# A change to a kernel

A Trainium2 kernel in raw Bass. Each change is traced through the code before it is run; then its result is given, and at the end why.

## The inputs

From the reference program:

~~~python
D_MODEL = 2048
BATCH = 1
SEQ = 256
DEPTH = 1
MIX_WIDTH = D_MODEL
POOL_WIDTH = MIX_WIDTH // 2
POOL_WINDOWS = (2, 4, 8, 16)
POOL_GROUP = POOL_WIDTH // len(POOL_WINDOWS)
ATTN_WIDTH = MIX_WIDTH - POOL_WIDTH
HEAD_DIM = 128
N_HEADS = ATTN_WIDTH // HEAD_DIM
DILATED_PATTERNS = ((128, 1), (512, 4), (2048, 16))
MAX_WINDOW = max(w for w, _ in DILATED_PATTERNS)
Q_BLOCK = 128
IN_WIDTH = POOL_WIDTH + 3 * ATTN_WIDTH
D_FF = 4 * D_MODEL
NORM_EPS = 1e-6
N_MEM = 256
D_MIX = D_MODEL
D_DELTA = D_MIX // 2
D_CONV = D_MIX - D_DELTA
DN_HEADS = 8
DN_HEAD_DIM = D_DELTA // DN_HEADS
DN_CONV_W = 4
DN_CHUNK = 64
CF_CONV_W = 31
XA_HEADS = 4
XA_HEAD_DIM = D_MODEL // XA_HEADS
D_FF_2 = 4 * D_MODEL
EPS = 1e-6
D_IN = 4 * D_DELTA + 2 * DN_HEADS + 2 * D_CONV
_drawn_inputs = setup_inputs
def setup_inputs(seed=0):
    out = dict(first_inputs(seed))
    for name, value in second_inputs(seed + 1).items():
        if name != "x":
            out[name + "_2"] = value
    return out
def setup_inputs(seed=0):
    import zlib
    import numpy as np
    out = dict(_drawn_inputs(seed))
    spreads = {}
    factors = {'norm_mix_g_2': 3.596,
     'dn_norm_g_2': 8.0,
     'cf_dw_b_2': 3.221,
     'cf_ln_g_2': 20.3,
     'cf_ln_b_2': 23.556,
     'norm_xa_g_2': 8.0,
     'norm_mem_g_2': 8.0,
     'norm_mlp_g_2': 12.62,
     'norm_final_g_2': 22.649}
    for name, (base, spread) in spreads.items():
        noise = np.random.default_rng([zlib.crc32(name.encode()), seed]).standard_normal(out[name].shape)
        drawn = base * np.exp(spread * noise) if base else spread * noise
        out[name] = __import__('jax').numpy.asarray(drawn.astype(out[name].dtype))
    for name, factor in factors.items():
        out[name] = (out[name] * factor).astype(out[name].dtype)
    return out
~~~

## The kernel

This version passes the check below. Parts that the changes do not touch are left out, as marked.

~~~python
from contextlib import ExitStack
import numpy as np
import concourse.bass as bass
from concourse import mybir
F32 = mybir.dt.float32
F32R = mybir.dt.float32r
ACT = mybir.ActivationFunctionType
ALU = mybir.AluOpType
AX_X = mybir.AxisListType.X
P = 128
T = 256
TT = T // P
# ... lines 13 to 18 left out
COLS = 1024
BANK = 512
STEP = 2
# ... lines 22 to 24 left out
SIDE = 32
HEADS = 8
HD = 128
CHUNK = 64
# ... lines 29 to 34 left out
XHD = D // XHEADS
# ... lines 36 to 38 left out
LEVELS = 6
# ... lines 40 to 68 left out
class Own:
    def __init__(self, eng, sem):
        self.eng, self.sem, self.n = eng, sem, 0
    def mark(self, ins):
        self.n += 1
        ins.then_inc(self.sem, 1)
    def wait(self):
        self.eng.wait_ge(self.sem, self.n)
def build(nc, x, mem, vectors, squares, alibi, pool_avg, w_in, pool_w, pool_scale, w_out, w_up, w_down,
          final_g, w_in2, a_log, dt_bias, w_out2, wq, wk, wv, wo, w1, w2, final_g2, out):
    ctx = ExitStack()
    with ctx:
# ... lines 81 to 85 left out
        def at(name, shape, where, dtype=F32):
            return nc.alloc_sbuf_tensor_at(name, shape, dtype, offset=base + int(where * KB))
# ... lines 88 to 93 left out
        SQ = at("squares", [P, 11, P], 112)
# ... lines 95 to 103 left out
        IDENT, TRI, SAME, NEGMASK, ONES = (SQ[:, n, :] for n in range(5))
# ... lines 105 to 150 left out
        def slot(n):
            return A0 + 8 * n
        def rows_at(name, n):
            return at(name, [P, TT, COLS], slot(n))[:]
        def units_at(name, n):
            return at(name, [P, U16, P], slot(n))
        U16 = TT * HEADS
        QTOK, KTOK, VTOK, ZTOK = rows_at("q_tok", 0), rows_at("k_tok", 1), rows_at("v_tok", 2), rows_at("z_tok", 9)
        GA, GBT = rows_at("glu_a", 8), rows_at("glu_gate", 5)
        CIN = at("conv_in", [P, HEADS, CONV - 1 + T], slot(3))
        COUT = at("conv_out", [P, HEADS, T], slot(4) + 1)
# ... lines 162 to 170 stand in the diff
        LT = units_at("lower_t", 5)
        ATT = units_at("attn_t", 4)
        XT = units_at("inverse_t", 3)
        PAIRS = HEADS
        XP = at("inverse", [P, PAIRS, P], slot(0))
        XM = at("inverse_half", [P, PAIRS, P], slot(0) + 4)
        WL = at("level_product", [P, PAIRS, P], slot(7))
        XN = at("inverse_half_t", [P, PAIRS, P], slot(7) + 4)
        OFF_DIAGONAL = at("level_masks", [P, LEVELS - 2, P], slot(10) + 4)
        KBG = at("k_beta_decayed", [P, TT, HEADS, HD], slot(0))
        U = at("u", [P, TT, HEADS, HD], slot(5))
# ... lines 182 to 224 left out
        ps = ctx.enter_context(nc.psum_tensor("ps", [P, 8, BANK], F32))
# ... lines 226 to 233 left out
        gates_landed = sem("gates_landed")
# ... lines 235 to 319 left out
        diag_ready = sem("diag_ready")
        qk2_turned = sem("qk2_turned")
        qk2_ready = sem("qk2_ready")
        rows_ready = sem("rows_ready")
        decsub_ready = sem("decsub_ready")
        decay_ready = sem("decay_ready")
        gram_done = sem("gram_done")
        gram_ready = sem("gram_ready")
# ... lines 328 to 330 left out
        w_done = sem("w_done")
        wl_ready = sem("wl_ready")
        xw_done = sem("xw_done")
        inv_done = sem("inv_done")
        inv_a = sem("inv_a")
# ... lines 336 to 397 left out
        ALL, FIRST, SECOND = (0, 1, 2, 3), (0, 1), (2, 3)
        BY_POOL = {(H_MLP, 1): SECOND, (H_IN2, 1): SECOND, (H_XQ, 1): SECOND, (H_MLP2, 1): SECOND, "cq": SECOND, "ck": SECOND, "cv": SECOND,
# ... lines 400 to 445 left out
        def move(eng, name, tokens, landed, before):
# ... lines 447 to 458 left out
            for i in tokens:
                for g in range(P // SIDE):
                    if name in ("bq", "bv"):
                        eng.dma_start(rs[g * SIDE:(g + 1) * SIDE, i].rearrange("p t h c -> p (t h c)"),
                                      rt[i * SIDE:(i + 1) * SIDE, g].rearrange("p t h c -> p (t h c)")).then_inc(landed, 16)
                    else:
                        eng.dma_start(rs[g * SIDE:(g + 1) * SIDE, :, i].rearrange("p t m r -> p t (m r)"),
                                      rt[i * SIDE:(i + 1) * SIDE, :, g * T:(g + 1) * T]).then_inc(landed, 16)
        def move_by_sp(eng, name):
            tokens = [i for i in ALL if i not in BY_POOL.get(name, ())]
            move(eng, name, tokens, hidden_landed, moved(name)[0] - 64 * len(tokens))
        def move_by_pool(eng, name):
            tokens = BY_POOL[name]
# ... lines 472 to 484 left out
            return VEC[:, 1, k:k + 1]
        def dw_tap(j, c):
            k = j * HEADS + c
# ... lines 488 to 493 stand in the diff
            sp.dma_start(SQ[:, 0, :], squares[:, 0, :]).then_inc(gains_landed, 16)
            sp.dma_start(VEC_RAW[:, 0, :], vectors[0]).then_inc(gains_landed, 16)
            def load(s, src):
# ... lines 497 to 504 left out
            def load_x(n, first, end):
                cols = slice(first * P, end * P)
                sp.dma_start(X[:, :, cols], x.rearrange("(t p) d -> p t d", p=P)[:, :, cols]).then_inc(x_landed[n], 16)
            def load_mlp(m, s0, p_m, h, up, down):
                rows = down.rearrange("(h s j p) n -> h s p j n", h=2, j=STEP, p=P)
# ... lines 510 to 552 left out
            sp.dma_start(OFF_DIAGONAL[:], squares[:, 11:, :]).then_inc(sq_landed, 16)
# ... lines 554 to 575 left out
        def _(pool):
# ... lines 577 to 582 left out
            pool.dma_start(alog[:], a_log.partition_broadcast(P)).then_inc(gates_landed, 16)
            pool.dma_start(dtb[:], dt_bias.partition_broadcast(P)).then_inc(gates_landed, 16)
            pool.memset(minus_ones[:], -1.0).then_inc(halves_ready, 1)
            def root(n, width, power=None, times=None):
                cols = slice(TT * n, TT * n + TT)
# ... lines 588 to 616 left out
            pool.dma_start(out.rearrange("(t p) d -> p t d", p=P), X[:]).then_inc(parked, 16)
            pool.wait_ge(parked, 16)
            pool.dma_start(MEM[:], mem.rearrange("(t p) d -> p t d", p=P)).then_inc(mem_landed, 16)
            move_by_pool(pool, "ck")
# ... lines 621 to 626 stand in the diff
            for n in range(2):
                own.mark(pool.tensor_tensor(l2r[:, n, :], l2[:, n, :], halves[:, 0:U16], ALU.pow))
            own.wait()
# ... lines 630 to 637 stand in the diff
            pool.wait_ge(turned, TURNED[H_MEM] + KT // 2)
            pool.memset(CIN31[:, :, 0:DW - 1], 0.0).then_inc(pad31_ready, 1)
            pool.wait_ge(uw_done, 2)
            pool.wait_ge(exps_ready, 1)
            for n in range(1, T // CHUNK - 1):
                pool.wait_ge(state_ready, n)
                pool.tensor_tensor(SD[:], ST[:], egl[:, n, :].unsqueeze(2).broadcast_to([P, HEADS, HD]), ALU.mult).then_inc(sd_ready, 1)
            pool.wait_ge(osq_ready, 1)
            own.mark(pool.tensor_scalar(osum[:], osum[:], 1.0 / HD, EPS, ALU.mult, ALU.add))
            own.wait()
            pool.tensor_tensor(orst[:], osum[:], halves[:, 0:U16], ALU.pow).then_inc(orst_ready, 1)
# ... lines 649 to 666 left out
            for t in range(TT):
                col = slice(TT * N_F2 + t, TT * N_F2 + t + 1)
                part = ss_part[:, t:t + 1]
# ... lines 670 to 678 left out
        def _(pe):
            def gains_turn():
                pe.wait_ge(gains_landed, 32)
                pe.transpose(ps[:, 0, 0:P], VEC_RAW[:, 0, :], IDENT).then_inc(vec_turned, 1)
# ... lines 683 to 845 left out
            def turn_probs(h):
# ... lines 847 to 852 left out
                pe.transpose(ps[:, 2 + s, T:NS], S1[:, s, T:NS], IDENT).then_inc(probs_turned, 1)
# ... lines 854 to 906 left out
            mlp(0, S_MLP, P_MLP, H_MLP)
            def turn_back(src, group, done):
                for t in range(TT):
# ... lines 910 to 918 stand in the diff
                    stationary(H_IN2)
                    pe.wait_ge(ba_split, 2)
                    for f in range(KT):
# ... lines 922 to 927 left out
                elif (k, j) == (PS - 1, 0):
                    pe.wait_ge(ba_columns, 1)
                    for t in range(TT):
                        last = pe.transpose(ps[:, 5, 2 * t * NBA:2 * (t + 1) * NBA], BAT[0:2 * NBA, t * P:(t + 1) * P], IDENT[0:2 * NBA, 0:2 * NBA])
                    last.then_inc(ba_turned, 1)
            def during_k(k, j):
                if (k, j) == (5, 0):
# ... lines 935 to 938 left out
                    pe.matmul(ps[:, 0, 0:U16], TRI, G16, start=True, stop=True)
                    pe.matmul(ps[:, 0, 16:16 + U16], SAME, G16, start=True, stop=True)
                    for n in range(T // CHUNK):
                        r = CHUNK * (n % 2)
                        last = pe.matmul(ps[:, n % 2, 32 + n // 2 * HEADS:32 + (n // 2 + 1) * HEADS], ONES[r:r + CHUNK, :],
                                         gate[r:r + CHUNK, n // 2, :], start=True, stop=True)
                    last.then_inc(gate_summed, 1)
            def during_v(k, j):
                if (k, j) == (2, 0):
                    left(P_IN2 + 1)
                    pe.transpose(ps[0:U16, 4, 0:P], gcs[:].rearrange("p t h -> p (t h)"), IDENT).then_inc(rows_ready, 1)
            def during_z(k, j):
                if (k, j) == (1, 0):
                    left(P_IN2 + 2)
                    pe.wait_ge(silu_ready, 2)
# ... lines 954 to 962 stand in the diff
                if k == 2:
                    left(P_IN2 + 3)
                    pe.wait_ge(qn_ready, 1)
                    turn_rows(lambda h, t: QTOK[:, t, h * HD:(h + 1) * HD], 1, qk2_turned)
                elif k == 3:
                    pe.wait_ge(qk2_ready, 1)
                    pe.wait_ge(kn_ready, 1)
                    turn_rows(lambda h, t: KTOK[:, t, h * HD:(h + 1) * HD], 1, qk2_turned)
                elif k == 4:
# ... lines 972 to 1003 stand in the diff
                if k == 4:
                    pe.wait_ge(ht_lo, KT * (H_MEM + 1))
                    pe.wait_ge(v_ready, 1)
                    for u in range(U16):
                        t, h = u // HEADS, u % HEADS
                        last = pe.matmul(ps[:, 4 + u // 4, (u % 4) * P:(u % 4 + 1) * P], XT[:, u, :], VTOK[:, t, h * HD:(h + 1) * HD], start=True, stop=True)
                    last.then_inc(uw_done, 1)
                elif k == 5:
                    pe.wait_ge(uw_ready, 1)
                    pe.wait_ge(kbg_ready, 1)
                    for h in range(HEADS):
                        for t in range(TT):
                            last = pe.matmul(ps[:, 4 + h // 2, (h % 2) * T + t * P:(h % 2) * T + (t + 1) * P],
                                             KBG[:, t, h, :], XT[:, t * HEADS + h, :], start=True, stop=True)
                    last.then_inc(uw_done, 1)
            def during_wk1(k, j):
# ... lines 1020 to 1023 left out
                rows = slice(r, r + CHUNK)
                if k == 0:
                    return
                if k % 2 == 0:
# ... lines 1028 to 1032 left out
                    for h in range(HEADS):
                        tokens = slice(t * P + r, t * P + r + CHUNK)
                        pe.matmul(ps[rows, 4 + h // 4, (h % 4) * P:(h % 4 + 1) * P], WT[:, h, tokens], ST[:, h, :], start=True, stop=True)
                        last = pe.matmul(ps[other, 6 + h // 4, (h % 4) * P:(h % 4 + 1) * P], QT2[:, h, tokens], ST[:, h, :], start=True, stop=True)
                    last.then_inc(ws_done, 1)
                else:
# ... lines 1039 to 1043 left out
                        pe.wait_ge(qs_ready, (1, 3, 4)[n - 1])
                    if n + 1 < T // CHUNK:
                        for h in range(HEADS):
                            last = pe.matmul(ps[:, 4 + h // 4, (h % 4) * P:(h % 4 + 1) * P], KTOK[rows, t, h * HD:(h + 1) * HD], U[rows, t, h, :], start=True, stop=True)
# ... lines 1048 to 1054 stand in the diff
                    left(P_KV + 2)
                    pe.wait_ge(o_final, TT)
                    turn8(lambda k, t: O[:, t, k, :], 0, 1)
            def during_out0(k, j):
# ... lines 1059 to 1081 left out
            pe.wait_ge(diag_ready, 1)
# ... lines 1083 to 1087 left out
            pe.wait_ge(inv_a, 2)
# ... lines 1089 to 1162 left out
        def _(act):
            own = Own(act, act_own)
            def split_next(s):
# ... lines 1166 to 1171 left out
                act.activation(WHI[:, s % NSPLIT], RAW[:, s % NRAW], ACT.Copy).then_inc(hi_ready, 1)
# ... lines 1173 to 1177 left out
            def split_tiles(h, g, first, end, group):
                for k in range(first, end):
                    act.wait_ge(turned, TURNED[h] + k // 2 + 1)
                    v = ps[:, 4 * group + (k % 8) // 2, (k % 2) * T:(k % 2 + 1) * T]
                    if g is None:
                        act.activation(HHI[:, k, :], v, ACT.Copy).then_inc(ht_hi, 1)
                    else:
                        act.activation(HHI[:, k, :], v, ACT.Copy, scale=gain(g(k))).then_inc(ht_hi, 1)
            def split_blocks(h, g0, half):
                wait_landed(act, (h, half))
                for m in range(KT // 2):
                    k = KT // 2 * half + m
                    act.activation(HHI[:, k, :].rearrange("p (j r) -> p j r", r=SIDE),
                                   blocks_of((h, half))[1][:, :, :, m, :].rearrange("p t i r -> p (t i) r"), ACT.Copy, scale=gain(g0 + k)).then_inc(ht_hi, 1)
            def left(s_end, p, t, dst, func=ACT.Copy, norm=None):
# ... lines 1193 to 1197 left out
                scale = 1.0
                if norm is not None:
                    act.wait_ge(rstd_ready, norm + 1)
                    scale = rstd_of(norm, t)
                act.activation(dst, ps[:, g:g + 2, :].rearrange("p b n -> p (b n)"), func, scale=scale).then_inc((out0, out1)[t], 1)
# ... lines 1203 to 1205 left out
            def mlp(m, s_m, p_m, norm, h, g_of):
                for half in range(2):
                    s0, p0, q0 = s_m + half * HALF_STEPS, p_m + half * HALF_PASSES, 8 * m + 4 * half
                    def hidden_hi(p):
                        act.wait_ge(hidden_squared, q0 + p + 1)
                        for t in range(TT):
                            act.activation(AHI[:, 8 * p:8 * p + 8, t * P:(t + 1) * P].rearrange("p m (i r) -> p m i r", r=SIDE),
                                           RS[:, t].rearrange("p i m r -> p m i r"), ACT.Copy).then_inc(at_hi, 1)
# ... lines 1214 to 1235 left out
            def turned_probs(h):
# ... lines 1237 to 1240 left out
                act.activation(PT1[:, s, :], ps[:, 2 + s, 0:NS], ACT.Copy).then_inc(pt_ready, 1)
# ... lines 1242 to 1247 left out
            act.activation(WHI[:, 0, 0], RAW[:, 0, 0], ACT.Copy).then_inc(first_hi, 1)
            act.wait_ge(raw_landed[0], 16)
            act.activation(WHI[:, 0, 1], RAW[:, 0, 1], ACT.Copy).then_inc(hi_ready, 1)
            split_tiles(H_IN, lambda k: G_IN + k, STEP, 2 * STEP, 1)
            for n in range(4):
                for k in range(PS):
# ... lines 1254 to 1264 left out
                    elif n in (1, 2) and k == 5:
                        wait_landed(act, ("aq", "ak")[n - 1])
                        act.activation((QT, KTT)[n - 1][:].rearrange("p h (j r) -> p h j r", r=SIDE),
                                       RS_U[:].rearrange("p t i m r -> p m (t i) r"), ACT.Copy).then_inc((qt_ready, kt_ready)[n - 1], 1)
# ... lines 1269 to 1283 left out
            for n in range(2):
                for k in range(PS):
                    if n > 0 or k >= AHEAD:
                        split_next(S_OUT + n * PS + k)
                    if (n, k) == (0, 2):
                        act.wait_ge(pooled, 1)
                        act.activation(DT[:].rearrange("p h t -> p (h t)"), ps[:, 4:8, :].rearrange("p b n -> p (b n)"), ACT.Copy).then_inc(pooled_ready, 1)
# ... lines 1291 to 1302 left out
            act.activation(BAW[:, :, 0:NBA], BARAW[:], ACT.Copy).then_inc(ba_split, 1)
            flat_low = ps[:, 0:4, :].rearrange("p b n -> p (b n)")
            flat_high = ps[:, 4:8, :].rearrange("p b n -> p (b n)")
            def conv_load(n):
# ... lines 1307 to 1310 left out
                act.activation(CIN[:, :, CONV - 1:].rearrange("p c (j r) -> p c j r", r=SIDE), RS[:].rearrange("p t i m r -> p m (t i) r"), ACT.Copy).then_inc(cin_ready, 1)
# ... lines 1312 to 1314 left out
            def back_store(n, dst):
                wait_landed(act, ("bq", None, "bv")[n])
                act.activation(dst[:, 0, :].rearrange("p (h i c) -> p h i c", h=HEADS, c=SIDE),
                               (RS_BQ, None, RS_BV)[n][:, :, 0].rearrange("p i h c -> p h i c"), ACT.Copy).then_inc(sec0, 1)
            def conv_store(dst, group):
                act.wait_ge(conv_back, 1)
                act.activation(dst[:, 0, :], ps[:, 4 * group:4 * group + 2, :].rearrange("p b n -> p (b n)"), ACT.Copy).then_inc(sec0, 1)
# ... lines 1322 to 1337 left out
            for k in range(PS):
# ... lines 1339 to 1341 left out
                elif k == 1:
                    act.wait_ge(ba_out, 1)
                    act.activation(beta[:], ba[:, :, 0:HEADS], ACT.Sigmoid).then_inc(beta_ready, 1)
                    act.wait_ge(gates_landed, 32)
                    act.activation(alog[:], alog[:], ACT.Exp).then_inc(ea_ready, 1)
                    act.wait_ge(adt_ready, 1)
                    act.activation(sp_e[:], sp_e[:], ACT.Exp, scale=-1.0).then_inc(spe_ready, 1)
                elif k == 3:
                    conv_load(0)
                elif k == 5:
                    act.wait_ge(gate_summed, 1)
                    act.activation(egl[:].rearrange("p (t b) h -> p b t h", b=2), ps[:, 0:2, 32:48].rearrange("p b (t h) -> p b t h", h=HEADS), ACT.Exp)
                    act.activation(gcs[:].rearrange("p t h -> p (t h)"), ps[:, 0, 0:U16], ACT.Copy).then_inc(gcs_ready, 1)
# ... lines 1355 to 1361 left out
            for k in range(PS):
# ... lines 1363 to 1367 left out
                elif k in (4, 5):
                    if k == 4:
                        act.wait_ge(rows_ready, 1)
                        act.activation(GROWS[0:U16, :], ps[0:U16, 4, 0:P], ACT.Copy).then_inc(diag_ready, 1)
# ... lines 1372 to 1390 left out
            for k in range(PS):
                split_next(S_IN2 + 4 * PS + k)
                if k == 0:
                    for t in range(TT):
# ... lines 1395 to 1402 stand in the diff
                    act.wait_ge(decsub_ready, 1)
                    act.activation(DEC[:], DEC[:], ACT.Exp).then_inc(decay_ready, 1)
            for k in range(PS):
                split_next(S_IN2 + 5 * PS + k)
                if k == 0:
                    left(S_IN2 + 5 * PS, P_IN2 + 4, 0, GA[:, 0, :], norm=N_IN2)
# ... lines 1409 to 1421 stand in the diff
                if k == 0:
                    left(S_KV, P_IN2 + 5, 0, GBT[:, 0, :], ACT.Sigmoid, N_IN2)
                    split_turned(H_MEM, lambda k: G_MEM + k, 0, 1)
# ... lines 1425 to 1427 left out
                elif k == 3:
                    wait_landed(act, "gl")
                    act.wait_ge(pad31_ready, 1)
                    act.activation(CIN31[:, :, DW - 1:].rearrange("p c (j r) -> p c j r", r=SIDE), RS_U[:].rearrange("p t i m r -> p m (t i) r"), ACT.Copy).then_inc(c31_in, 1)
                    act.wait_ge(c31_in, 1)
                    act.wait_ge(bke_ready, 1)
                    for t in range(TT):
                        for h in range(HEADS):
                            last = act.activation(KBG[:, t, h, :], KTOK[:, t, h * HD:(h + 1) * HD], ACT.Copy, scale=bke[:, t, h:h + 1])
                    last.then_inc(kbg_ready, 1)
                elif k == 4:
                    act.wait_ge(uw_done, 1)
                    act.activation(U[:].rearrange("p t h d -> p (t h d)"), flat_high, ACT.Copy).then_inc(uw_ready, 1)
                elif k == 5:
                    act.wait_ge(uw_done, 2)
                    act.activation(WT[:].rearrange("p h t -> p (h t)"), flat_high, ACT.Copy).then_inc(uw_ready, 1)
# ... lines 1444 to 1451 left out
            for k in range(PS):
# ... lines 1453 to 1456 left out
                if k == 1:
                    act.wait_ge(state_done, 1)
                    act.activation(ST[:], ps[:, 4:6, :].rearrange("p b (h d) -> p (b h) d", d=HD), ACT.Copy).then_inc(state_ready, 1)
                elif k == 3:
                    act.wait_ge(attn_done, 1)
                    act.activation(O[0:CHUNK, 0], ps[0:CHUNK, 6:8, :].rearrange("p b (h d) -> p (b h) d", d=HD), ACT.Copy).then_inc(qs_ready, 1)
                elif k % 2 == 0 and k:
                    n = k // 2
                    t, rows = n // 2, slice(CHUNK * (n % 2), CHUNK * (n % 2) + CHUNK)
                    other = slice(CHUNK - rows.start, P - rows.start)
                    act.wait_ge(ws_done, n)
                    act.activation(O[rows, t], ps[other, 6:8, :].rearrange("p b (h d) -> p (b h) d", d=HD), ACT.Copy).then_inc(qs_ready, 1)
# ... lines 1469 to 1495 left out
            for k in range(PS):
# ... lines 1497 to 1503 left out
                elif k in (3, 4):
                    act.wait_ge(c_final, k - 2)
                    for c in range(4 * k - 12, 4 * k - 8):
                        act.activation(CS[:, c, :], COUT31[:, c, :], ACT.Silu, scale=dw_vec(1, c), bias=dw_vec(2, c)).then_inc(cs_ready, 1)
                        act.wait_ge(cs_ready, c + 1)
                        act.activation(HHI[:, HEADS + c, :], CS[:, c, :], ACT.Copy).then_inc(ht_hi, 1)
            for k in range(PS):
                split_next(S_OUT2 + PS + k)
                if k in (1, 3):
                    n = (k - 1) // 2
                    wait_landed(act, ("xk0", "xk1")[n])
                    act.activation(KXT[:, 8 * n:8 * n + 8, :].rearrange("p h (j r) -> p h j r", r=SIDE),
                                   (RS_XQ, RS_U)[n][:].rearrange("p t i m r -> p m (t i) r"), ACT.Copy).then_inc(kx_ready, 1)
                elif k == 6:
                    split_blocks(H_XQ, G_XQ, 0)
            def xprobs_of(h, b0):
# ... lines 1520 to 1523 left out
                for q in range(TT):
                    last = act.activation(PX[:, s, q, :], ps[:, b0 + s, q * T:(q + 1) * T], ACT.Exp, bias=nmax[:, s, q:q + 1],
                                          scale=float(XHD) ** -0.5, accum_out=den[:, h, q:q + 1])
                last.then_inc(xprobs, 1)
            def xturned_probs(h, b0):
# ... lines 1529 to 1532 left out
                act.activation(PXT[:, s].rearrange("p k t -> p (k t)"), ps[:, b0 + 2 + s, :], ACT.Copy).then_inc(xpt, 1)
            for n in range(2):
                for k in range(PS):
# ... lines 1536 to 1543 left out
                    elif (n, k) == (1, 2):
                        act.wait_ge(kx_turned, 1)
                        act.activation(QXT[:, 0:8, :].rearrange("p k t -> p (k t)"), flat_high, ACT.Copy).then_inc(kx_ready, 1)
# ... lines 1547 to 1556 left out
            act.activation(QXT[:, 8:16, :].rearrange("p k t -> p (k t)"), flat_low, ACT.Copy).then_inc(kx_ready, 1)
# ... lines 1558 to 1577 left out
            def scale_early(t, c):
# ... lines 1579 to 1581 left out
                act.activation(v, v, ACT.Copy, scale=rstd_of(N_F2, t)).then_inc(early_final, 1)
# ... lines 1583 to 1593 left out
        def _(dve):
            own = Own(dve, dve_own)
            def split_next(s):
# ... lines 1597 to 1600 left out
                dve.tensor_tensor(WLO[:, s % NRAW], RAW[:, s % NRAW], WHI[:, s % NSPLIT].bitcast(F32), ALU.subtract).then_inc(lo_ready, 1)
# ... lines 1602 to 1756 left out
            dve.tensor_tensor(WLO[:, 0, 0], RAW[:, 0, 0], WHI[:, 0, 0].bitcast(F32), ALU.subtract).then_inc(first_lo, 1)
            dve.wait_ge(hi_ready, 1)
            dve.tensor_tensor(WLO[:, 0, 1], RAW[:, 0, 1], WHI[:, 0, 1].bitcast(F32), ALU.subtract).then_inc(lo_ready, 1)
# ... lines 1760 to 1808 left out
            def final(n, dst):
                dve.wait_ge(final_landed, 16)
                for t in range(TT):
                    dve.wait_ge(rstd_ready, n + 1)
                    dve.scalar_tensor_tensor(dst[:, t, :], X[:, t, :], rstd_of(n, t), GB[:], ALU.mult, ALU.mult).then_inc(x_final, 1)
            dve.wait_ge(ba_split, 1)
            dve.tensor_tensor(BAW[:, :, NBA:], BARAW[:], BAW[:, :, 0:NBA].bitcast(F32), ALU.subtract).then_inc(ba_split, 1)
            low = ps[:, 0:4, :].rearrange("p b n -> p (b n)")
            high = ps[:, 4:8, :].rearrange("p b n -> p (b n)")
# ... lines 1818 to 1853 left out
            def conv_store(dst, group):
                dve.wait_ge(conv_back, 1)
                dve.tensor_copy(dst[:, 1, :], ps[:, 4 * group + 2:4 * group + 4, :].rearrange("p b n -> p (b n)")).then_inc(sec1, 1)
# ... lines 1857 to 1862 left out
            def sum_squares(n):
                dve.wait_ge(l2_sq, n + 1)
                dve.tensor_reduce(l2[:, n, :], SQT[:].rearrange("p t h d -> p (t h) d"), AX_X, ALU.add).then_inc(l2_sum, 1)
            def softplus_gate():
# ... lines 1867 to 1871 left out
                own.mark(dve.tensor_tensor(sp_z[:], sp_z[:], sp_e[:], ALU.mult))
                own.wait()
                own.mark(dve.tensor_tensor(sp_q[:], sp_z[:], sp_z[:], ALU.mult))
                own.wait()
                own.mark(dve.tensor_scalar(sp_p[:], sp_q[:], 1.0 / (2 * LOG_TERMS - 1), None, ALU.mult))
                for n in range(LOG_TERMS - 2, 0, -1):
                    own.wait()
                    own.mark(dve.scalar_tensor_tensor(sp_p[:], sp_p[:], 1.0 / (2 * n + 1), sp_q[:], ALU.add, ALU.mult))
                own.wait()
                own.mark(dve.scalar_tensor_tensor(sp_p[:], sp_p[:], 1.0, sp_z[:], ALU.add, ALU.mult))
                own.mark(dve.tensor_scalar(adt[:], adt[:], 0.0, None, ALU.max))
                own.wait()
                own.mark(dve.scalar_tensor_tensor(sp_p[:], sp_p[:], 2.0, adt[:], ALU.mult, ALU.add))
                own.wait()
# ... lines 1886 to 1893 stand in the diff
                return units.rearrange("p u c -> p (u c)")
            def halves_of(lv):
                return each_pair(SQ[:, 5 + lv, :])
# ... lines 1897 to 1917 left out
            for k in range(PS):
                split_next(S_IN2 + PS + k)
                if k == 0:
                    left(S_IN2 + PS, P_IN2, QTOK[:, 1, :], N_IN2)
                    dve.wait_ge(gates_landed, 32)
# ... lines 1923 to 1929 left out
                elif 3 <= k < 3 + CONV:
                    if k == 6:
                        dve.wait_ge(gcs_ready, 1)
                        dve.tensor_tensor(kd[:].rearrange("p t h -> p (t h)"), ps[:, 0, 16:16 + U16], gcs[:].rearrange("p t h -> p (t h)"), ALU.subtract).then_inc(kd_sub, 1)
# ... lines 1934 to 1965 left out
            for k in range(PS):
# ... lines 1967 to 1978 left out
                elif k == 4:
                    dve.wait_ge(gates_landed, 64)
                    own.mark(dve.tensor_tensor(DEC[:], DEC[:], gcs[:].rearrange("p t h -> p (t h)").unsqueeze(2).broadcast_to([P, U16, P]), ALU.subtract))
                elif k == 5:
                    dve.wait_ge(sec0, 3)
                    dve.wait_ge(sec1, 3)
                    dve.wait_ge(sq_landed, 16)
# ... lines 1986 to 1999 stand in the diff
                xpt = XT[:, 0:PAIRS, :]
                if k == 0:
                    left(S_IN2 + 5 * PS, P_IN2 + 4, GA[:, 1, :], N_IN2)
                    own.wait()
                    own.mark(dve.tensor_tensor(xpt, eye, WL[:], ALU.subtract))
                elif k == 1:
                    own.wait()
                    dve.tensor_tensor(XM[:], XP[:], halves_of(1), ALU.mult).then_inc(xm_ready, 1)
                elif k <= LEVELS:
                    if k > 2:
                        own.mark(dve.transpose(flat(xpt), flat(XP[:])))
                        own.wait()
                        dve.tensor_tensor(XN[:], xpt, halves_of(k - 1), ALU.mult).then_inc(xn_ready, 1)
# ... lines 2013 to 2019 stand in the diff
                        own.mark(dve.tensor_tensor(XT[:, PAIRS:, :], XP[:], each_pair(TRI), ALU.mult))
                split_next(S_IN2 + 5 * PS + k)
                if k == 0:
                    own.wait()
                    own.mark(dve.transpose(flat(XP[:]), flat(xpt)))
                elif k == 1:
# ... lines 2026 to 2032 stand in the diff
                    dve.wait_ge(inv_done, 1)
# ... lines 2034 to 2040 stand in the diff
            for k in range(PS):
                split_next(S_KV + k)
                if k == 0:
# ... lines 2044 to 2056 left out
            for k in range(PS):
# ... lines 2058 to 2060 left out
                rows = slice(r, r + CHUNK)
                if k == 0:
                    dve.wait_ge(uw_ready, 1)
                elif k % 2 == 0:
                    dve.wait_ge(ws_done, n)
                    dve.tensor_tensor(U[rows, t], U[rows, t], two(4)[rows], ALU.subtract).then_inc(vn_ready, 1)
                else:
                    if 1 <= n < T // CHUNK - 1:
                        dve.wait_ge(state_done, n + 1)
                        dve.wait_ge(sd_ready, n)
                        dve.tensor_tensor(ST[:], SD[:], two(4), ALU.add).then_inc(state_ready, 1)
                    if r:
# ... lines 2073 to 2077 left out
                        dve.tensor_tensor(O[seen, t], O[seen, t], two(6)[seen], ALU.add).then_inc(o_ready, 1)
# ... lines 2079 to 2091 left out
            for k in range(PS):
# ... lines 2093 to 2101 left out
                elif k == 1:
                    dve.wait_ge(c_summed, 1)
                    for n in range(2):
                        v = COUT31[:, 4 * n:4 * n + 4, :]
                        dve.scalar_tensor_tensor(v, ps[:, 0, 0:T].unsqueeze(1).broadcast_to([P, 4, T]), -1.0 / COLS, v,
                                                 ALU.mult, ALU.add).then_inc(c_centred, 1)
                elif k == 2:
                    dve.wait_ge(c_sq_summed, 1)
                    dve.tensor_scalar(LN_VAR[:], ps[:, 1:3, 0], 1.0 / COLS, EPS, ALU.mult, ALU.add).then_inc(c_var, 1)
# ... lines 2111 to 2115 left out
                    for n in range(2):
                        v = COUT31[:, 4 * n:4 * n + 4, :]
                        dve.tensor_tensor(v, v, ps[:, 3, 0:T].unsqueeze(1).broadcast_to([P, 4, T]), ALU.mult).then_inc(c_final, 1)
                elif k in (3, 4):
                    for c in range(4 * k - 12, 4 * k - 8):
                        dve.wait_ge(ht_hi, KT * H_OUT2 + HEADS + c + 1)
                        dve.tensor_tensor(HLO[:, HEADS + c, :], CS[:, c, :], HHI[:, HEADS + c, :].bitcast(F32), ALU.subtract).then_inc(ht_lo, 1)
# ... lines 2123 to 2186 left out
            def add_last(t, c):
                dve.wait_ge(last_done, 2 * t + c + 1)
                v = X[:, t, COLS + c * BANK:COLS + (c + 1) * BANK]
                dve.scalar_tensor_tensor(v, ps[:, 4 * GROUPS[-1] + 2 * t + c, :], rstd_of(N_MLP2, t), v, ALU.mult, ALU.add).then_inc(last_added, 1)
            def gain_last(t, c):
                dve.wait_ge(last_added, 2 * t + c + 1)
                cols = slice(COLS + c * BANK, COLS + (c + 1) * BANK)
                dve.tensor_tensor(LAST[:, t, c * BANK:(c + 1) * BANK], X[:, t, cols], GB[:, cols], ALU.mult).then_inc(gained, 1)
# ... lines 2195 to 2209 left out
def kernel(**inputs):
# ... lines 2211 to 2215 left out
    def rows(*names):
# ... lines 2217 to 2244 left out
~~~

## The check

Each version is built for the chip and then run in the instruction-level simulator with its race detector on. The run must end, and the outputs must be finite and agree with the reference within bounds. A version can fail by a data race, a semaphore race, a deadlock, NaN or inf, wrong values, a read of memory that it has not written, or a refusal by the build. The simulator fills memory that was never written with NaN and refuses most reads of bytes that still belong to an earlier tile.

## Change 1, to the kernel above

~~~diff
--- before.py
+++ after.py
@@ -162,9 +162,10 @@
         SQT = at("squared", [P, TT, HEADS, HD], slot(6))
         MEM_JUNK = at("memory_squares", [P, D], slot(7))
         KB_ = at("k_beta", [P, TT, HEADS, HD], slot(7))
-        QT2 = at("q2_t", [P, HEADS, T], slot(6))
+        KQT = at("kq_t", [P, 3, HEADS, T], slot(4))
+        QT2 = KQT[:, 2]
         KT2 = at("k2_t", [P, HEADS, T], slot(3))
-        KBT = at("k_beta_t", [P, HEADS, T], slot(4))
+        KBT = KQT[:, 0]
         GROWS = at("gate_rows", [P, P], slot(10) + 3)
         scratch = nc.dram_tensor("gate_scratch", (U16, P), F32, kind="Internal").ap()
         DEC = units_at("decay", 0)
@@ -488,6 +489,9 @@
             return VEC[:, 2 + k // 124, k % 124:k % 124 + 1]
         def blocks(w):
             return w.rearrange("(s j p) n -> s p j n", j=STEP, p=P)
+        def by_bank(units):
+            return units.rearrange("p (b u) c -> p b u c", u=2)
+        w_units, xw_units = (ps[:, 4:8, 2 * P * n:2 * P * (n + 1)].rearrange("p b (u c) -> p b u c", c=P) for n in range(2))
         block = ctx.enter_context(nc.Block())
         @block.sync
         def _(sp):
@@ -621,6 +625,8 @@
             move_by_pool(pool, "bq")
             root(N_MEM, D)
             move_by_pool(pool, "cv")
+            pool.wait_ge(diag_ready, 1)
+            pool.dma_start(scratch[:, :], GROWS[0:U16, :]).then_inc(gates_landed, 16)
             pool.wait_ge(l2_sum, 2)
             own.mark(pool.tensor_scalar(l2[:], l2[:], EPS, None, ALU.add))
             own.wait()
@@ -630,8 +636,6 @@
             pool.tensor_scalar(l2r[:, 0, :], l2r[:, 0, :], float(HD) ** -0.5, None, ALU.mult).then_inc(l2_ready, 1)
             move_by_pool(pool, "bv")
             pool.wait_ge(qk2_turned, 1)
-            pool.wait_ge(diag_ready, 1)
-            pool.dma_start(scratch[:, :], GROWS[0:U16, :]).then_inc(gates_landed, 16)
             pool.wait_ge(gates_landed, 48)
             pool.dma_start(DEC[:], scratch.partition_broadcast(P)).then_inc(gates_landed, 16)
             move_by_pool(pool, "gl")
@@ -910,9 +914,13 @@
                     for c in range(HEADS):
                         last = pe.transpose(ps[:, 4 * group + 2 * t + c // 4, (c % 4) * P:(c % 4 + 1) * P], src[:, c, t * P:(t + 1) * P], IDENT)
                 last.then_inc(done, 1)
-            def pairs(lhs, rhs, bank):
-                for h in range(PAIRS):
-                    last = pe.matmul(ps[:, bank + h // 4, (h % 4) * P:(h % 4 + 1) * P], lhs[:, h, :], rhs[:, h, :], start=True, stop=True)
+            def pairs(lhs, rhs, part, groups=range(P // SIDE), out=0, left_of=0, right_of=0):
+                for n in range(PAIRS):
+                    for g in groups:
+                        h = (n + 2 * g) % PAIRS
+                        own, of_out, of_left, of_right = (slice(b * SIDE, (b + 1) * SIDE) for b in (g, g ^ out, g ^ left_of, g ^ right_of))
+                        c = 2 * P * part + h % 2 * P + of_right.start
+                        last = pe.matmul(ps[of_out, 4 + h // 2, c:c + SIDE], lhs[own, h, of_left], rhs[own, h, of_right], start=True, stop=True)
                 return last
             def during_q(k, j):
                 if (k, j) == (PS - 2, 0):
@@ -954,9 +962,9 @@
                     turn_back(COUT, 0, conv_back)
             def during_ga(k, j):
                 if (k, j) == (7, 1):
-                    pe.wait_ge(gram_ready, 2)
+                    pe.wait_ge(gram_ready, 4)
                     for h in range(HEADS):
-                        last = pe.transpose(ps[:, 4 + h // 4, (h % 4) * P:(h % 4 + 1) * P], LT[:, HEADS + h, :], IDENT)
+                        last = pe.transpose(ps[:, 4 + h // 2, (h % 2) * P:(h % 2 + 1) * P], LT[:, HEADS + h, :], IDENT)
                     last.then_inc(lp_turned, 1)
                 if j:
                     return
@@ -972,32 +980,31 @@
                     pe.wait_ge(qk2_ready, 2)
                     pe.wait_ge(kb_ready, 1)
                     turn_rows(lambda h, t: KB_[:, t, h, :], 1, qk2_turned)
-                elif k in (6, 7):
-                    if k == 6:
-                        pe.wait_ge(qk2_ready, 3)
-                        pe.wait_ge(decsub_ready, 1)
-                    else:
-                        pe.wait_ge(gram_ready, 1)
-                    with_ = KBT if k == 6 else QT2
-                    for u in range(U16):
-                        t, h = u // HEADS, u % HEADS
-                        last = pe.matmul(ps[:, 4 + u // 4, (u % 4) * P:(u % 4 + 1) * P],
-                                         KT2[:, h, t * P:(t + 1) * P], with_[:, h, t * P:(t + 1) * P], start=True, stop=True)
+                elif k == 6:
+                    pe.wait_ge(qk2_ready, 3)
+                    for n in range(U16):
+                        for r in (0, CHUNK):
+                            u = (n + r // CHUNK * HEADS) % U16
+                            t, h = u // HEADS, u % HEADS
+                            tokens = slice(t * P + r, t * P + r + CHUNK)
+                            last = pe.matmul(ps[r:r + CHUNK, 4 + u // 4, (u % 4) * P:(u % 4 + 1) * P],
+                                             KT2[:, h, tokens], KQT[:, 0::2, h, tokens], start=True, stop=True)
                     last.then_inc(gram_done, 1)
             def during_gb(k, j):
                 if 2 <= k <= LEVELS:
                     if j == 0:
                         pe.wait_ge(xm_ready, k - 1)
-                        pairs(LT, XM, 4).then_inc(w_done, 1)
+                        across = int(k == LEVELS)
+                        pairs(LT, XM, 0, out=across, left_of=across).then_inc(w_done, 1)
                     elif k < LEVELS:
                         pe.wait_ge(wl_ready, k - 1)
                         pe.wait_ge(xn_ready, k - 1)
-                        pairs(XN, WL, 6).then_inc(xw_done, 1)
+                        pairs(XN, WL, 1).then_inc(xw_done, 1)
                     else:
                         pe.wait_ge(inv_a, 1)
                         pe.wait_ge(xn_ready, k - 1)
-                        pairs(WL, XN, 4)
-                        pairs(XN, WL, 6).then_inc(inv_done, 1)
+                        pairs(WL, XN, 0, groups=(1, 3), out=1, left_of=1)
+                        pairs(XN, WL, 1, groups=(0, 2), right_of=1).then_inc(inv_done, 1)
             def during_wk0(k, j):
                 if j:
                     return
@@ -1048,7 +1055,9 @@
                         last.then_inc(state_done, 1)
                     if r:
                         for h in range(HEADS):
-                            last = pe.matmul(ps[:, 6 + h // 4, (h % 4) * P:(h % 4 + 1) * P], ATT[:, t * HEADS + h, :], U[:, t, h, :], start=True, stop=True)
+                            for b in (0, CHUNK):
+                                own, g = slice(b, b + CHUNK), (h + b // 16) % HEADS
+                                last = pe.matmul(ps[own, 6 + g // 4, (g % 4) * P:(g % 4 + 1) * P], ATT[own, t * HEADS + g, own], U[own, t, g, :], start=True, stop=True)
                         last.then_inc(attn_done, 1)
             def during_wv1(k, j):
                 if (k, j) == (6, 0):
@@ -1395,8 +1404,8 @@
                         left(S_IN2 + 4 * PS, P_IN2 + 3, t, ZTOK[:, t, :], ACT.Silu, N_IN2)
                 if k in (2, 3, 4):
                     act.wait_ge(qk2_turned, k - 1)
-                    dst = (QT2, KT2, KBT)[k - 2]
-                    act.activation(dst[:].rearrange("p h t -> p (h t)"), flat_high, ACT.Copy).then_inc(qk2_ready, 1)
+                    dst = (QT2, KT2[:], KBT)[k - 2]
+                    act.activation(dst.rearrange("p h t -> p (h t)"), flat_high, ACT.Copy).then_inc(qk2_ready, 1)
                 if k == 3:
                     back_store(2, VTOK)
                 elif k == 6:
@@ -1409,13 +1418,12 @@
                 elif k == LEVELS:
                     act.wait_ge(w_done, k - 1)
                     act.wait_ge(xw_done, k - 2)
-                    act.activation(WL[:], ps[:, 4:6, :].rearrange("p b (u c) -> p (b u) c", c=P), ACT.Copy).then_inc(inv_a, 1)
+                    act.activation(by_bank(WL[:]), w_units, ACT.Copy).then_inc(inv_a, 1)
                     act.wait_ge(inv_done, 1)
                     act.wait_ge(inv_b, 1)
                     for r in (0, CHUNK):
                         rows, cols = slice(r, r + SIDE), slice(r + SIDE, r + CHUNK)
-                        last = act.activation(XT[rows, 0:PAIRS, cols], ps[rows, 4:6, :].rearrange("p b (u c) -> p (b u) c", c=P)[:, :, cols],
-                                              ACT.Copy, scale=-1.0)
+                        last = act.activation(by_bank(XT[rows, 0:PAIRS, cols]), w_units[rows, :, :, cols], ACT.Copy, scale=-1.0)
                     last.then_inc(inv_a, 1)
             for k in range(PS):
                 split_next(S_KV + k)
@@ -1886,8 +1894,6 @@
                 dve.wait_ge(ea_ready, 1)
                 dve.scalar_tensor_tensor(gate[:], sp_p[:], -1.0, alog[:].unsqueeze(1).broadcast_to([P, TT, HEADS]), ALU.mult, ALU.mult).then_inc(gate_ready, 1)
             eye = IDENT.unsqueeze(1).broadcast_to([P, PAIRS, P])
-            w_units = ps[:, 4:6, :].rearrange("p b (u c) -> p (b u) c", c=P)
-            xw_units = ps[:, 6:8, :].rearrange("p b (u c) -> p (b u) c", c=P)
             def each_pair(m):
                 return m.unsqueeze(1).broadcast_to([P, PAIRS, P])
             def flat(units):
@@ -1986,14 +1992,17 @@
                     own.wait()
                     dve.tensor_tensor(DEC[:], DEC[:], NEGMASK.unsqueeze(1).broadcast_to([P, U16, P]), ALU.add).then_inc(decsub_ready, 1)
                 elif k in (6, 7):
-                    dve.wait_ge(gram_done, k - 5)
+                    dve.wait_ge(gram_done, 1)
                     dve.wait_ge(decay_ready, 1)
                     dst = LT if k == 6 else ATT
-                    dve.tensor_tensor(dst[:].rearrange("p u c -> p (u c)"), high, DEC[:].rearrange("p u c -> p (u c)"), ALU.mult).then_inc(gram_ready, 1)
+                    for r in (0, CHUNK):
+                        rows = slice(r, r + CHUNK)
+                        grams = high[rows].rearrange("p (u n c) -> p n u c", n=2, c=CHUNK)[:, k - 6]
+                        dve.tensor_tensor(dst[rows, :, rows], grams, DEC[rows, :, rows], ALU.mult).then_inc(gram_ready, 1)
                     if k == 7:
                         dve.wait_ge(lp_turned, 1)
-                        dve.wait_ge(gram_ready, 1)
-                        own.mark(dve.tensor_tensor(LT[:, 0:PAIRS, :], LT[:, 0:PAIRS, :], w_units, ALU.add))
+                        dve.wait_ge(gram_ready, 2)
+                        own.mark(dve.tensor_tensor(by_bank(LT[:, 0:PAIRS, :]), by_bank(LT[:, 0:PAIRS, :]), w_units, ALU.add))
                         own.wait()
                         own.mark(dve.tensor_tensor(WL[:], LT[:, 0:PAIRS, :], each_pair(SQ[:, 5, :]), ALU.mult))
             for k in range(PS):
@@ -2013,7 +2022,7 @@
                     if k < LEVELS:
                         dve.wait_ge(w_done, k - 1)
                         dve.wait_ge(sq_landed, 32)
-                        dve.tensor_tensor(WL[:], w_units, each_pair(OFF_DIAGONAL[:, k - 2, :]), ALU.mult).then_inc(wl_ready, 1)
+                        dve.tensor_tensor(by_bank(WL[:]), w_units, by_bank(each_pair(OFF_DIAGONAL[:, k - 2, :])), ALU.mult).then_inc(wl_ready, 1)
                     else:
                         dve.wait_ge(xn_ready, k - 1)
                         dve.tensor_tensor(xpt, xpt, each_pair(TRI), ALU.mult).then_inc(inv_b, 1)
@@ -2026,7 +2035,7 @@
                     dve.tensor_tensor(XN[:], xpt, halves_of(1), ALU.mult).then_inc(xn_ready, 1)
                 elif k < LEVELS:
                     dve.wait_ge(xw_done, k - 1)
-                    own.mark(dve.tensor_tensor(XP[:], XP[:], xw_units, ALU.subtract))
+                    own.mark(dve.tensor_tensor(by_bank(XP[:]), by_bank(XP[:]), xw_units, ALU.subtract))
                     own.wait()
                     dve.tensor_tensor(XM[:], XP[:], halves_of(k), ALU.mult).then_inc(xm_ready, 1)
                 elif k == LEVELS:
@@ -2034,7 +2043,7 @@
                     own.wait()
                     for r in (0, CHUNK):
                         rows, cols = slice(r, r + SIDE), slice(r + SIDE, r + CHUNK)
-                        last = dve.tensor_scalar(XT[rows, PAIRS:, cols], xw_units[rows, :, cols], -1.0, None, ALU.mult)
+                        last = dve.tensor_scalar(by_bank(XT[rows, PAIRS:, cols]), xw_units[rows, :, :, cols], -1.0, None, ALU.mult)
                     last.then_inc(inv_b, 1)
                 else:
                     dve.tensor_tensor(heads(VTOK), heads(VTOK), per_head(beta[:]), ALU.mult).then_inc(v_ready, 1)
~~~

### Trace

1. The diff, hunk by hunk.
 - SBUF: `KQT` [P,3,8,256] at slot 4; `KBT` = plane 0, `QT2` = plane 2.
 - `by_bank`, `w_units`, `xw_units`: both views now lie in PSUM banks 4-7, columns 0:256 and 256:512. Before, w was in banks 4-5 and xw in 6-7.
 - Pool: scratch DMA and `diag_ready` wait move ahead of `l2_sum`.
 - `pairs`: 32x32 products, with parts, groups and block offsets.
 - `during_ga`: transposes in banks 4-7, `gram_ready` 4, one gram pass with `KQT[:, 0::2]`, no `decsub_ready` wait.
 - `during_gb`: calls of the new `pairs`.
 - `during_wk1`: 64-row attention products.
 - ACT: `dst` form, `WL` copy, last `XT` copy.
 - DVE: `grams` halves into `LT` and `ATT`, sum into `LT`, `WL`, `XP`, last `XT` write.

2. `KQT` takes 3·8·256·4 = 24576 bytes, slots 4, 5 and 6. Plane 0 is the old KBT address and plane 2 the old QT2 address. Plane 1 coincides with `LT` in slot 5, but `0::2` picks only planes 0 and 2. ACT writes QT2, KT2 and KBT, giving `qk2_ready` 1, 2, 3, and PE waits for 3. The new name reads only written bytes.

3. Pool: is the moved wait circular? `diag_ready` comes from ACT in the v section at k=4, after `rows_ready` from PE at (2,0). The printed producers do not wait on `l2_ready`; ACT's line before it is left out. `gates_landed` has 32 from the two gate loads, 48 after scratch, 64 after DEC. The scratch DMA follows `diag_ready`, which descends from gate sums that already used the waits for 32. The DEC load still waits for 48, which is the full count of the DRAM write. No cycle or ambiguous wait shows.

4. Gram. n=0: r=0 gives u=0, bank 4, rows 0:64; r=64 gives u=8, bank 6, rows 64:128. n=7: u=7, bank 5, and u=15, bank 7. n=15: u=15 and u=7. Every bank column of both row halves is written. Columns are 64 of K·KB then 64 of K·Q, and `grams[:, k-6]` picks 0 for LT and 1 for ATT. K is 128 for all, so no separate row tiles exist. The dropped `decsub_ready` wait guarded DEC, which PE does not read; DVE still waits for `decay_ready`. ACT's last read of banks 4-7 is closed by `qk2_ready` 3.

5. ATT in slot 4 overwrites KBT: DVE waits `gram_done` 1, after all PE reads. `gram_ready` becomes 2 after k=6 and 4 after k=7. PE transposes into banks 4-7 only after 4, so DVE's gram reads have ended. DVE's wait for 2 covers both LT writes.

6. Do unwritten blocks of LT matter? The 64x64 off-diagonal blocks keep older slot 5 bytes. The transpose and the addition read them, then `WL` is masked by `SQ[:, 5, :]`. With finite old bytes the product is zero. The earlier writer of most of slot 5 is left out, so nothing rests on it. `pairs` reads only diagonal 32-blocks, or neighbours inside one chunk.

7. Level products. k=2: g=0, n=0 gives h=0, bank 4, column 0; g=3 gives h=6, bank 7, column 96. k=3 is the same pattern. The unwritten blocks of w hold turned LT and are masked by `OFF_DIAGONAL`. The unwritten blocks of xw hold grams, so `XP` collects finite rubbish outside its 32-blocks. `pairs` never reads it. After the last transpose, TRI masks everything but the upper half of each chunk, and the 32x32 block there is overwritten by the last ACT and DVE writes. Values close.

8. Last level, k=6. g=0: `LT[0:32, h, 32:64]` transposed times `XM[0:32, h, 0:32]` lands in rows 32:64, columns of block 0. `pairs(WL, XN, 0, groups=(1, 3), ...)` reads WL rows 32:64, columns 0:32, which is that block, and writes rows 0:32, columns of block 1. The second call, for g=0, reads `WL[0:32, h, 32:64]`, written by g=1, and also writes rows 0:32. The algebra closes.

9. Those two calls share quadrants. First call, n=7, g=1: h=1, bank 4, quadrant 0, from row tile 1. Second call, n=0, g=0: h=0, bank 4, quadrant 0, from row tile 0. Only the g=3 matmul lies between, and no wait. The Trainium skill's PSUM page says two TensorE writes from different row tiles into one bank and quadrant collide. The suspicion stays open as a bank conflict between PE instructions.

10. Levels 2 to 5 across engines: does sharing banks 4-7 bring PE and DVE together? PE w raises `w_done`, DVE reads w and raises `wl_ready`, PE writes xw and raises `xw_done`, DVE reads xw, waits on its own semaphore, and raises `xm_ready`. PE waits for that before the next w. At k=6, ACT reads w after `w_done`, and PE waits `inv_a` 1 before writing. These close.

11. The last reads. ACT: `act.wait_ge(inv_done, 1)`, `act.wait_ge(inv_b, 1)`, then `act.activation(by_bank(XT[rows, 0:PAIRS, cols]), w_units[rows, :, :, cols], ...)`. For r=0 this is partitions 0:32 of banks 4, 5, 6, 7; for r=64, partitions 64:96. DVE: `dve.wait_ge(inv_done, 1)`, `own.wait()`, then `dve.tensor_scalar(by_bank(XT[rows, PAIRS:, cols]), xw_units[rows, :, :, cols], ...)`, with the same partitions and the same four banks.
 Does a semaphore order them? `inv_b` 1 is raised by `dve.tensor_tensor(xpt, xpt, each_pair(TRI), ALU.mult).then_inc(inv_b, 1)`, before DVE's PSUM reads. The later increment comes with those reads, but ACT asks only for 1. DVE does not wait for ACT's second `inv_a` before its reads. Both are released by the same `inv_done`. Nothing orders them.
 Before the change ACT read banks 4-5 and DVE 6-7, so no order was needed. The columns differ now, but the PSUM page of the Trainium skill says collisions go by bank and quadrant, reads against reads included. This is a bank conflict.

12. Attention: ATT and U rows `own` give out rows `own`. h=0: b=0 uses bank 6, b=64 uses head 4, bank 7. h=7: head 7 bank 7, and head 3 bank 6. Each row tile keeps its own quadrants. Only diagonal ATT blocks are read, and both are written.

13. Operands: `by_bank` on a [P,8,32] slice gives three free dimensions. The DVE and ACT operands are fp32 and only one input is in PSUM. No build fault shows.

14. Weighing: the wrong-value, deadlock and unwritten-read suspicions close or rest on unseen lines. The unordered ACT and DVE reads of banks 4-7 in the same quadrants follow from printed lines on every schedule that the semaphores allow. The row-tile meeting of step 9 comes just before. Both are the same kind of fault. The forecast is a PSUM bank conflict, reported as a data race.

Verdict before the run: it fails with a data race (chance of passing: 19 in 100).

### Result

The version read memory that it had not written, or went out of bounds.

~~~text
RuntimeError: Attempt to read data for sbuf tensor lower_t_117 (id: 75) accessed memory that's potentially conflicting with
  - hidden_v_81 (line 87, 
~~~

## Trying a fix

The message refuses a read of lower_t_117, which is LT, because some of its bytes still belong to hidden_v_81. Line 87 is the allocation line in `at`; the rest is cut. Before the change one full-width product wrote all of LT. Now `dst[rows, :, rows]` writes rows 0:64 by columns 0:64 and rows 64:128 by columns 64:128 only. After `gram_ready` 4, PE transposes `LT[:, HEADS + h, :]` at full width, and DVE's sum reads `LT[:, 0:PAIRS, :]` whole. Step 6 noticed the blocks but asked only for finite values. They need a write: zeros, which the masked decay used to supply. DVE at k == 6 is the place, since the old full write stood behind the same waits there. ATT needs none, because its printed reader takes diagonal blocks only.

~~~diff
--- before.py
+++ after.py
@@ -1996,4 +1996,7 @@
                     dve.wait_ge(decay_ready, 1)
                     dst = LT if k == 6 else ATT
+                    if k == 6:
+                        for r in (0, CHUNK):
+                            dve.memset(LT[r:r + CHUNK, :, CHUNK - r:P - r], 0.0)
                     for r in (0, CHUNK):
                         rows = slice(r, r + CHUNK)
~~~

The two memsets fill the missing 64x64 blocks of all 16 units. They precede both `gram_ready` increments on DVE, so the waits for 2 and 4 cover them and no count changes. The new writes reach only bytes that the old product wrote at this point. The main risk is what the first fault hid: the bank sharing of steps 9 and 11 remains, a real hazard on the chip, which a detector that compares bytes may let pass. Chance of passing: 73 in 100.

The patched version failed with a data race.

~~~text
PsumBankConflict: PSUM bank conflict (core 0): PE WRITE(ps) and the earlier PE WRITE(ps) both use PSUM bank 4, partitions 0-31, and nothing orders them: the earlier instruction is PE instruction #5958 and engine PE is only synchronized with PE instructions through #5931. PSUM collision: two Tensor Engine matmuls from different row tiles (stationary operands at SBUF partitions 32 and 0, tiling mode 32x32) write the same PSUM bank quadrant (partitions 0-31 and 0-31) without ordering. The PE array runs different row tiles of one tiling mode concurrently; on trn2 this is NRT error 1004 (PSUM_COLLISION) at 4 or more fp32 columns per matmul and silently wrong sums at 1-2 columns. Order the two with a semaphore wait, or put them on different banks. (neuron-cc's scheduler fences such pairs, in a pass concourse does not run; Tile serializes the accesses to each PSUM bank.)
[cut]
~~~

### A second try, on top of the first

The run is past the unwritten read, so the first cause is cured; a fault that it hid now shows. Step 9 named it. Two TensorE writes meet in bank 4, partitions 0-31, with stationary operands at partitions 32 and 0, and PE is synchronized only through #5931, before #5958. At level 6 `pairs(WL, XN, 0, groups=(1, 3), out=1, left_of=1)` writes unit 1 there from row tile 1. `pairs(XN, WL, 1, groups=(0, 2), right_of=1)` then writes unit 0 there from row tile 0. The change moved both results into banks 4-7. PE needs a wait between the calls: a sixth `w_done`, raised after ACT's wait for 5. Step 11 is the same slip: after `inv_done`, ACT and DVE read partitions 0:32 and 64:96 of banks 4-7 unordered. DVE must wait for ACT's `inv_a` 2.

~~~diff
--- before.py
+++ after.py
@@ -1004,5 +1004,6 @@
                         pe.wait_ge(inv_a, 1)
                         pe.wait_ge(xn_ready, k - 1)
-                        pairs(WL, XN, 0, groups=(1, 3), out=1, left_of=1)
+                        pairs(WL, XN, 0, groups=(1, 3), out=1, left_of=1).then_inc(w_done, 1)
+                        pe.wait_ge(w_done, k)
                         pairs(XN, WL, 1, groups=(0, 2), right_of=1).then_inc(inv_done, 1)
             def during_wk0(k, j):
@@ -2044,4 +2045,5 @@
                 elif k == LEVELS:
                     dve.wait_ge(inv_done, 1)
+                    dve.wait_ge(inv_a, 2)
                     own.wait()
                     for r in (0, CHUNK):
~~~

Levels 2 to 6 raise `w_done` to 5 and the first call makes 6, which is k, so PE completes that call before changing row tiles. ACT needs only `inv_done` and the earlier `inv_b` 1 to raise `inv_a` 2, so DVE's wait closes no printed cycle. The values stay as they were. The remaining risk is another pair of accesses in the shared banks, or a left-out line that uses these counts. Chance of passing: 80 in 100.

The patched version passed the check.

The runs confirm the missing write and then the row-tile meeting; the passing version was not run on a chip. It cures both. "zeros, which the masked decay used to supply" rests on mask contents not printed. The wait for `inv_a` 2 was never run alone. The waits give up the overlap of the last two products and of the last two reads; banks 4-5 and 6-7, as before the change, would keep it.

## Why change 1 failed

The deciding rule for `LT` is the check's: most reads of bytes that still belong to an earlier tile are refused, whatever mask follows. The old product through `dst[:].rearrange("p u c -> p (u c)")` gave every byte a writer.

The second rule is in the Trainium skill's PSUM page: different row tiles may not write one bank and quadrant at once. Two engines' reads collide there too. Before the change banks 4-5 and 6-7 kept the last two reads apart. The last two products were full 128-row matmuls into different banks, so they had neither separate row tiles nor a shared bank; the change brought both.

Harm on a chip from the stale blocks of `LT` is unclear. Finite bytes would drop out if the masks are zero there, but the mask contents are not printed. The bank collisions are a hazard on a chip.

The trace in hindsight. Step 6 saw that the blocks "keep older slot 5 bytes", then closed with "With finite old bytes the product is zero". That answers a question of values, while the check refuses the read itself. Setting `dst[rows, :, rows]` beside `LT[:, 0:PAIRS, :]` in DVE's sum decided the case. Step 14 let the suspicion go in the same way.

Step 9 held, and the second run reported it once the read was mended. Step 11 follows from the same rule and the printed waits, but no run reported it. The forecast of a PSUM bank conflict named a real fault that comes later than the refused read. The patched version orders both meetings and keeps the shared banks.

To carry over. When a write of a reused tile is narrowed to diagonal blocks, compare it with the full extent of each later read, such as DVE's sum here. A mask applied afterwards does not make the read of an earlier tile's bytes acceptable to this check. When results move into shared PSUM banks, or a matmul is cut into row tiles, look for two accesses that can now meet in one bank and quadrant, and for the order that separate banks had made unnecessary.
